# A change to a kernel

A Trainium2 kernel in Tile. Each change is traced through the code before it is run; then its result is given, and at the end why.

## The inputs

From the reference program:

~~~python
D_MODEL = 1024
BATCH = 1
SEQ = 1024
DEPTH = 1
LRU_HEADS = 16
LRU_HEAD_DIM = 64
D_LRU = LRU_HEADS * LRU_HEAD_DIM
SC_GROUPS = 8
SC_GROUP_DIM = 64
D_SC = SC_GROUPS * SC_GROUP_DIM
D_MIX = D_LRU + D_SC
D_IN = 2 * D_LRU + 3 * D_SC
LRU_CONV_WIDTH = 4
SC_CONV_WIDTH = 3
RG_C = 8.0
D_FF = 3 * D_MODEL
FFN_CONV_WIDTH = 3
EPS = 1e-6
MLA_HEADS = 4
QK_NOPE_DIM = 128
QK_ROPE_DIM = 64
QK_DIM = QK_NOPE_DIM + QK_ROPE_DIM
V_HEAD_DIM = 128
Q_LORA_RANK = 512
KV_LORA_RANK = 256
MLA_WIDTH = MLA_HEADS * V_HEAD_DIM
ROPE_THETA = 10000.0
Q_BLOCK = 128
POOL_WINDOWS = (2, 4, 8, 16)
POOL_GROUPS = len(POOL_WINDOWS)
POOL_WIDTH = D_MODEL - MLA_WIDTH
POOL_GROUP_DIM = POOL_WIDTH // POOL_GROUPS
MIX_WIDTH = MLA_WIDTH + POOL_WIDTH
IN_SPLITS = (Q_LORA_RANK, KV_LORA_RANK, QK_ROPE_DIM, MLA_WIDTH, POOL_WIDTH, POOL_WIDTH)
IN_WIDTH = sum(IN_SPLITS)
RMS_EPS = 1e-6
LN_EPS = 1e-5
_drawn_inputs = setup_inputs
def setup_inputs(seed=0):
    out = dict(first_inputs(seed))
    for name, value in second_inputs(seed + 1).items():
        if name != "x":
            out[name + "_2"] = value
    return out
def setup_inputs(seed=0):
    import zlib
    import numpy as np
    out = dict(_drawn_inputs(seed))
    spreads = {}
    factors = {'norm1_g': 3.446,
     'lru_ba': 8.0,
     'lru_bx': 8.0,
     'norm2_g': 5.073,
     'final_g': 2.819,
     'q_norm_g_2': 8.0,
     'kv_norm_g_2': 8.0,
     'pool_scale_2': 3.38,
     'ln_b_2': 2.869}
    for name, (base, spread) in spreads.items():
        noise = np.random.default_rng([zlib.crc32(name.encode()), seed]).standard_normal(out[name].shape)
        drawn = base * np.exp(spread * noise) if base else spread * noise
        out[name] = __import__('jax').numpy.asarray(drawn.astype(out[name].dtype))
    for name, factor in factors.items():
        out[name] = (out[name] * factor).astype(out[name].dtype)
    return out
~~~

## The kernel

This version passes the check below. Parts that the changes do not touch are left out, as marked.

~~~python
import math
from contextlib import ExitStack
import numpy as np
import concourse.bass as bass
import concourse.tile as tile
from concourse import mybir
from concourse._compat import with_exitstack
F32 = mybir.dt.float32
F32R = mybir.dt.float32r
BF16 = mybir.dt.bfloat16
I32 = mybir.dt.int32
AF = mybir.ActivationFunctionType
ALU = mybir.AluOpType
ADD, SUB, MUL, MAX = ALU.add, ALU.subtract, ALU.mult, ALU.max
PSUM = bass.MemoryType.PSUM
DRAM = bass.MemoryType.DRAM
P = 128
S = 1024
D = 1024
NT = 8
NU = 23
NU_LATE = 35
# ... lines 23 to 36 left out
def turn_parts(e):
    x = (2.0 ** e / (2 * math.pi)) % 1.0
    parts = []
    for s in (12, 24, 36):
        q = round(x * 2.0 ** s) / 2.0 ** s
        parts.append(q)
        x -= q
    return parts
@with_exitstack
def kernel_body(ctx: ExitStack, tc: tile.TileContext, I, out):
    nc = tc.nc
    V, A, G, PE, SY = nc.vector, nc.scalar, nc.gpsimd, nc.tensor, nc.sync
    cp = ctx.enter_context(tc.tile_pool(name="cp", bufs=1))
    dp = ctx.enter_context(tc.tile_pool(name="dp", bufs=1, space=DRAM))
    pools = {}
    def open_pool(nm, space=bass.MemoryType.SB):
        pools[nm] = tc.alloc_tile_pool(name=nm, bufs=1, space=space, reuse_waits="tile")
    def close_pool(nm):
        pools.pop(nm).release()
    count = [0]
    sizes = {"U": NU}
    def U(nm, dt=F32, shape=(P, 1024)):
        count[0] += 1
        return pools["u"].tile(list(shape), dt, name=f"{nm}_{count[0]}", tag="U", bufs=sizes["U"])
# ... lines 61 to 78 stand in the diff
    def f(ap):
        return ap.bitcast(F32)
    def split(src, nm, shape=(P, 1024), E=V):
        hi = U(nm + "h", F32R, shape)
        lo = U(nm + "l", F32R, shape)
        A.copy(hi, src)
        E.tensor_tensor(lo, src, f(hi), SUB)
        return hi, lo
    def products(ps, terms, first=True, last=True):
        n = len(terms)
        for j, (l, r) in enumerate(terms):
            PE.matmul(ps, lhsT=l, rhs=r, start=(first and j == 0), stop=(last and j == n - 1),
                      skip_group_check=not first)
    def three(l, r, li, ri):
        return [(l[0][li], r[0][ri]), (l[0][li], r[1][ri]), (l[1][li], r[0][ri])]
    cst = cp.tile([P, N_CST], F32, name="cst")
    ident = cst[:, 0:P]
# ... lines 96 to 101 left out
    sp8 = cp.tile([P, 8], F32, name="sp8")
    nsp8 = cp.tile([P, 8], F32, name="nsp8")
    open_pool("u")
# ... lines 105 to 111 stand in the diff
        SY.dma_start(t, ap.partition_broadcast(P))
        return t
    A.dma_start(cst, I["cst"])
# ... lines 115 to 121 left out
    def vec_load():
        r_lru = I["lru_conv_w"][0].rearrange("j (c p) -> (j c) p", p=P)
        SY.dma_start(rows[0:32, 0, :], r_lru)
        for j, nm in enumerate(("lru_conv_b", "lru_ba", "lru_bx", "lru_lambda")):
            dst, src = rows[32 + 8 * j:40 + 8 * j, 0, :], I[nm][0].rearrange("(c p) -> c p", p=P)
            if nm == "lru_bx":
                SY.dma_start(dst[:, 0:64], src[:, 64:128])
                SY.dma_start(dst[:, 64:128], src[:, 0:64])
            else:
                SY.dma_start(dst, src)
        SY.dma_start(rows[64:76, 0, :], I["sc_conv_w"][0].rearrange("j (c p) -> (j c) p", p=P))
        SY.dma_start(rows[76:80, 0, :], I["q_norm_g_2"].rearrange("(c p) -> c p", p=P))
        SY.dma_start(rows[80:82, 0, :], I["kv_norm_g_2"].rearrange("(c p) -> c p", p=P))
        SY.dma_start(rows[82:86, 0, :], I["pool_scale_2"].rearrange("(c p) -> c p", p=P))
        r_ffn = I["ffn_conv_w"][0].rearrange("j (c p) -> (j c) p", p=P)
# ... lines 137 to 143 stand in the diff
        A.copy(vec[:, 0:86], ps[:, 0:86])
        A.copy(fvec[:, 0:72], ps[:, 128:200])
        A.copy(fvec[:, 72:144], ps[:, 256:328])
# ... lines 147 to 150 left out
        A.activation(t[2], t[1], AF.Exp, scale=-1.0)
# ... lines 152 to 166 left out
    def vcol(k):
        return vec[:, k:k + 1]
# ... lines 169 to 172 left out
    def later(d, fn):
        due.setdefault(now[0] + d, []).append(fn)
    def tick():
        now[0] += 1
        for fn in due.pop(now[0], ()):
            fn()
    def drain():
        while due:
            tick()
    ORDER = (1, 6, 2, 7, 5, 4, 3)
    GROUP = {1: "x", 2: "x", 6: "y", 7: "y", 4: "y", 5: "z", 3: "z"}
    FIRST = (1, 6, 5)
    Hop = {}
    class Pair:
        def __init__(self, ap, c0, c1, nm, done):
# ... lines 188 to 222 stand in the diff
                self.ps[g] = PB(self.nm)
            w, h = self.op.pop(m), Hop[m]
            terms = []
            for k in range(4):
                terms += [(w[:, 0, k], h[:, 0, k]), (w[:, 0, k], h[:, 1, k]), (w[:, 1, k], h[:, 0, k])]
            products(self.ps[g], terms, m in FIRST, True)
        def evac(self, m):
            ps = self.ps[GROUP[m]]
            n0, n1 = slice(0, 512), slice(512, 1024)
            if m == 1:
                self.z = U(self.nm + "z"), U(self.nm + "z")
            za, zb = self.z
            if m == 1:
                A.copy(zb[:, n0], ps)
# ... lines 237 to 249 stand in the diff
                self.done(*z)
    class Pairs:
        AHEAD = 5
        def __init__(self, pairs):
            self.pairs = pairs
# ... lines 255 to 268 stand in the diff
                    p, m = self.prep_seq[0]
                    p.prep_hi(m)
                p, m = self.prep_seq[self.n_prep]
                p.prep_lo(m)
# ... lines 273 to 291 stand in the diff
                self.step()
                if self.n_prod == len(self.seq) - 4 and near_end is not None:
                    near_end()
            p, m = self.seq[-1]
            p.evac(m)
# ... lines 297 to 304 left out
    class Norm:
        def __init__(self, gB, inplace, keep):
            self.gB, self.inplace, self.keep, self.st, self.raw = gB, inplace, keep, {}, {}
            Hop.clear()
        def a(self, t):
            xn = U("xn")
            ss = small("ss", 4, 4)
            self.st[t] = (xn, ss)
            A.activation(xn, X[t], AF.Square, accum_out=ss[:, 0:1])
            A.activation(ss[:, 1:2], ss[:, 0:1], AF.Sqrt, scale=1.0 / D, bias=eps[:, 0:1])
            V.reciprocal(ss[:, 2:3], ss[:, 1:2])
            if self.keep is not None and not self.inplace:
                SY.dma_start(self.keep[t], X[t])
        def b(self, t, N=None):
            N = N or G
            xn, ss = self.st[t]
            inv, tmp, v = ss[:, 2:3], ss[:, 3:4], ss[:, 0:1]
            N.tensor_scalar(v, v, 1.0 / D, RMS_EPS, MUL, ADD)
            N.tensor_tensor(tmp, inv, v, MUL)
            N.tensor_tensor(tmp, tmp, inv, MUL)
            N.tensor_scalar(tmp, tmp, -0.5, 1.5, MUL, ADD)
            N.tensor_tensor(inv, tmp, inv, MUL)
            dst = X[t] if self.inplace else xn
            V.scalar_tensor_tensor(dst, X[t], inv, self.gB, MUL, MUL)
            if self.inplace:
                SY.dma_start(self.keep[t], dst)
# ... lines 331 to 342 stand in the diff
                A.copy(Hop[m][:, 0, :, sl], src)
                V.tensor_tensor(Hop[m][:, 1, :, sl], src, f(Hop[m][:, 0, :, sl]), SUB)
# ... lines 345 to 561 stand in the diff
    GY_d = [dp.tile([P, S], F32, name=f"GY{e}") for e in range(24)]
    R_d = [dp.tile([P, D], F32, name=f"R{t}") for t in range(NT)]
    R2_d = [dp.tile([P, D], F32, name=f"Q{t}") for t in range(NT)]
    gwt = {}
    LOW, HIGH = slice(0, 64), slice(64, 128)
    def gate_weights_load():
        t = gwt["raw"] = U("gates", F32, (P, 8, P))
        for nm, cols in (("lru_wa", (LOW, HIGH)), ("lru_wx", (HIGH, LOW))):
            w = I[nm][0].rearrange("(c two) i j -> two i c j", two=2)
            for rows_, half, col in zip((LOW, HIGH), (0, 1), cols):
                SY.dma_start(t[rows_, :, col], w[half])
    def stacked(src, rows_, hi, lo=None):
        other = HIGH if rows_ == LOW else LOW
        lo_t = hi if lo is None else lo
        A.copy(hi[rows_], src[rows_])
        V.tensor_tensor(lo_t[other], src[rows_], f(hi[rows_]), SUB)
        if lo is not None:
            A.copy(hi[other], src[rows_])
            V.tensor_tensor(lo[rows_], src[rows_], f(hi[rows_]), SUB)
    def store(dst, t):
        later(2, lambda: SY.dma_start(dst, t))
    def lru_pair(c):
        st = {}
        def conv_0(zx, zg):
            st["xc"] = U("xc")
            A.activation(st["xc"], zx, AF.Identity, bias=vcol(32 + c), scale=lw(3, c))
            gw = U("gw", F32R, (P, 4, P))
            for j, r in enumerate((LOW, HIGH)):
                stacked(gwt["raw"][:, c, :], r, gw[:, 2 * j], gw[:, 2 * j + 1])
            st["gw"] = gw
# ... lines 592 to 595 left out
            st["ge"] = zg
        def cut(j):
            t = U("xs", F32R)
# ... lines 599 to 617 stand in the diff
            a, b = st["a"], st["b"] = U("a"), U("b")
            A.activation(b, r, AF.Tanh, scale=sp8[:, c:c + 1])
            A.activation(a, r, AF.Exp, scale=nsp8[:, c:c + 1])
            A.activation(r, a, AF.Square)
            V.scalar_tensor_tensor(b, r, 1.0, b, ADD, MUL)
        def lru_3():
            A.activation(st["b"], st["b"], AF.Sqrt)
        def lru_4():
# ... lines 626 to 628 left out
            G.tensor_tensor(i, i, st.pop("ge"), MUL)
            store(Y_d[c], i)
            st.clear()
        def done(zx, zg):
            later(1, lambda: conv_0(zx, zg))
            later(2, lambda: (tap(zx, 1), gelu(zg)))
            later(3, lambda: tap(zx, 2))
# ... lines 636 to 646 stand in the diff
        st = {}
        def mul(zc, zs):
            V.tensor_tensor(zc, zc, zs, MUL)
            st["v"] = zc
        def tap_0():
            st["o"] = U("sco")
            A.activation(st["o"], st["v"], AF.Copy, scale=vcol(64 + 2 * 4 + c))
        def tap(j):
            o, v = st["o"], st["v"]
            V.scalar_tensor_tensor(o[:, j:], v[:, :S - j], vcol(64 + (2 - j) * 4 + c), o[:, j:], MUL, ADD)
# ... lines 657 to 663 left out
    def b_pair(c):
        def out(z, j):
            V.tensor_tensor(z, z, sc_t.pop(c + j), MUL)
            store(Y_d[8 + c + j], z)
        def done(z0, z1):
            later(1, lambda: out(z0, 0))
            later(2, lambda: out(z1, 1))
        return Pair(w_in, 2048 + c * P, 2048 + (c + 1) * P, f"wb{c}", done)
# ... lines 672 to 678 stand in the diff
    NF = 24
    def ff_pair(fi):
        st = {}
# ... lines 682 to 689 left out
        def mul():
            V.tensor_tensor(st["u"], st["u"], st["g"], MUL)
            store(GY_d[fi], st["u"])
            st.clear()
        def done(zg, zu):
            later(1, lambda: tap_0(zu, NF, "u"))
            later(2, lambda: (tap_0(zg, 0, "g"), tap(zu, NF, "u", 1)))
            later(3, lambda: tap(zu, NF, "u", 2))
            later(4, lambda: tap(zg, 0, "g", 1))
            later(5, lambda: tap(zg, 0, "g", 2))
            later(6, gelu)
# ... lines 701 to 707 stand in the diff
    GA_d = [dp.tile([P, S], F32, name=f"GA{h}") for h in range(4)]
    LQ_d = [dp.tile([P, S], F32, name=f"LQ{j}") for j in range(4)]
    LKV_d = [dp.tile([P, S], F32, name=f"LKV{j}") for j in range(2)]
    KR_d = dp.tile([P, S], F32, name="KR")
    pw_t = {}
    def pool_weights():
        t = U("pw", F32, (P, 4, P))
        SY.dma_start(t, I["pool_w_2"].rearrange("g c d -> c g d"))
        later(6, lambda: pw_t.update(w=split(t, "pw", (P, 4, P))))
    def pool_pair(g):
        st = {}
        def level(lvl):
            u, w = st["u"], 2 ** lvl
            if lvl == 0:
                src, o = u, U("us")
            else:
                src = st["o"]
                o = U("us")
            A.copy(o[:, 0:w], src[:, 0:w])
            V.tensor_tensor(o[:, w:], src[:, w:], src[:, :S - w], ADD)
            st["o"] = o
        def mean():
            o, u, w = st["o"], st["u"], 2 ** (g + 1)
            V.tensor_tensor(o[:, 0:w], o[:, 0:w], cst[:, 130:130 + w], MUL)
            V.tensor_scalar(o[:, w:], o[:, w:], 1.0 / w, None, MUL)
            V.tensor_tensor(o, o, u, SUB)
# ... lines 734 to 747 stand in the diff
            st["u"], st["gb"] = zu, zg
            later(1, lambda: A.activation(zg, zg, AF.Silu))
# ... lines 750 to 753 left out
            later(g + 6, product)
            later(g + 8, fin)
        return Pair(w_in2, 1344 + g * P, 1856 + g * P, f"wu{g}", done)
    def low_pair(store_d, j, c0, nm):
# ... lines 758 to 760 left out
        return Pair(w_in2, c0 + j * P, c0 + (j + 1) * P, nm, done)
# ... lines 762 to 771 left out
    def kr_load():
        raw = U("wkr", F32, (P, 8, P))
        src = w_in2[:, 768:832].rearrange("(k p) c -> p k c", p=P)
        SY.dma_start(raw[:, :, 0:64], src)
        SY.dma_start(raw[:, :, 64:128], src)
# ... lines 777 to 794 stand in the diff
    sd = dp.tile([32, S], F32, name="sin_d")
    nd = dp.tile([32, S], F32, name="nsin_d")
    def angles():
        pos = I["positions_2"]
# ... lines 799 to 804 left out
        for j, fn in enumerate(steps):
            later(4 + j, fn)
    def angles_2(pi, w, w2):
        ang, c, n, acc = (w[:, j, :] for j in range(4))
        q1, q2, fin, _ = (w2[:, j, :] for j in range(4))
# ... lines 810 to 814 left out
        steps.append(begin)
        def part(e, first):
            m = MAGIC * 2.0 ** e
            V.tensor_scalar(c, ang, m, None, ADD)
            V.tensor_scalar(c, c, m, None, SUB)
            V.tensor_tensor(ang, ang, c, SUB)
            V.tensor_scalar(n, c, 2.0 ** -e, None, MUL)
            ka, kb, kc = turn_parts(e)
            V.tensor_scalar(q1, n, ka, None, MUL)
            V.tensor_scalar(q2, q1, MAGIC, None, ADD)
            V.tensor_scalar(q2, q2, MAGIC, None, SUB)
            V.tensor_tensor(q1, q1, q2, SUB)
            V.scalar_tensor_tensor(q1, n, kb, q1, MUL, ADD)
            V.scalar_tensor_tensor(q1, n, kc, q1, MUL, ADD)
            if first:
                V.tensor_copy(acc, q1)
            else:
                V.tensor_tensor(acc, acc, q1, ADD)
        for e in (19, 7, -5):
            steps.append(lambda e=e: part(e, e == 19))
        def end():
            V.scalar_tensor_tensor(acc, ang, 1.0 / (2 * math.pi), acc, MUL, ADD)
            V.tensor_scalar(q2, acc, MAGIC, None, ADD)
            V.tensor_scalar(q2, q2, MAGIC, None, SUB)
            V.tensor_tensor(acc, acc, q2, SUB)
            V.tensor_scalar(n, acc, 0.25, None, ADD)
            V.tensor_scalar(q2, n, MAGIC, None, ADD)
            V.tensor_scalar(q2, q2, MAGIC, None, SUB)
            V.tensor_tensor(n, n, q2, SUB)
            TP = 2 * math.pi * (1 - 2.0 ** -22)
            A.activation(q1, acc, AF.Sin, scale=TP)
            A.activation(c, n, AF.Sin, scale=TP)
            V.tensor_scalar(fin, q1, -1.0, None, MUL)
        steps.append(end)
        def out():
            for q in range(4):
                sl = slice(32 * q, 32 * q + 32)
                SY.dma_start(cd[:, q * 256:(q + 1) * 256], c[sl, :])
                SY.dma_start(sd[:, q * 256:(q + 1) * 256], q1[sl, :])
                SY.dma_start(nd[:, q * 256:(q + 1) * 256], fin[sl, :])
        steps.append(out)
        return steps
    def start():
        for t in range(2):
            X[t] = U(f"x{t}")
            SY.dma_start(X[t], I["x"][0, t * P:(t + 1) * P, :])
        gB = g_bcast(I["norm1_g"][0, :], "g1")
        for t in range(2, 4):
            X[t] = U(f"x{t}")
            SY.dma_start(X[t], I["x"][0, t * P:(t + 1) * P, :])
        mix.load(2)
        for t in range(4, NT):
            X[t] = U(f"x{t}")
            SY.dma_start(X[t], I["x"][0, t * P:(t + 1) * P, :])
# ... lines 869 to 879 stand in the diff
    drain()
    out1.run(ffn, False, R_d)
    later(30, angles)
    ffn.run(out2.begin)
    drain()
    out2.run(second, True, R2_d)
    later(2, pool_weights)
    kr = {}
# ... lines 888 to 896 stand in the diff
    R3_d = [dp.tile([P, D], F32, name=f"RR{t}") for t in range(NT)]
    LQ, LKV, KR, GA = {}, {}, {}, {}
    QN, QT, KN, VV = {}, {}, {}, []
    w_uq = I["w_uq_2"].rearrange("(k p) c -> p k c", p=P)
    w_ukv = I["w_ukv_2"]
    def mm_rows(ps, y, w, t, halves=(0, 1)):
        for n in halves:
            terms = []
            li = (slice(None), slice(t * P, (t + 1) * P))
            ri = (slice(None), slice(n * 512, (n + 1) * 512))
            for e in range(len(y)):
                terms += three(y[e], w[e], li, ri)
            products(ps[:, n * 512:(n + 1) * 512], terms)
    def fetch(nm, src):
        t = U(nm)
        SY.dma_start(t, src)
        return t
    def low_norm(store, n, gk, width, nm):
# ... lines 915 to 920 left out
        parts = split(acc, nm)
        def sums():
            ps = PS("lss")
            for h in range(2):
                hs = slice(h * 512, (h + 1) * 512)
                products(ps[:, hs], [(ones_r, x[:, hs]) for x in parts])
            later(1, lambda: fin(ps))
# ... lines 928 to 992 left out
    def q_rope_load(p):
        raw = U("wqr", F32, (P, 4, P))
        for j in range(2):
            c0 = (2 * p + j) * 192 + 128
            SY.dma_start(raw[:, :, 64 * j:64 * j + 64], w_uq[:, :, c0:c0 + 64])
        return raw
    def q_rope(p, raw):
        w = split(raw, "wqr", (P, 4, P))
        ps = PS("qr")
        for n in range(2):
            terms = []
# ... lines 1004 to 1008 left out
    def q_rope_fin(a, b, p):
        hi, lo = split(rotate_2(a, b), "qr")
# ... lines 1011 to 1014 left out
    def q_nope_load(p):
        raw = U("wqn", F32, (P, 2, 4, P))
# ... lines 1017 to 1020 left out
    def q_nope(p, raw):
        w = split(raw, "wqn", (P, 2, 4, P))
        for j in range(2):
            ps = PS("qn")
            for n in range(2):
                terms = []
# ... lines 1027 to 1031 left out
    def keys_values():
        w = [split(t, "wkv") for t in wkv_raw]
        def kn(h):
            ps = PS("kn")
            for n in range(2):
                terms = []
# ... lines 1038 to 1043 left out
        for t2 in range(4):
# ... lines 1045 to 1047 left out
            for j in range(2):
                t = 2 * t2 + j
                terms = []
# ... lines 1051 to 1090 left out
    def attention(kn):
        N = 32
        sm_t, pt_t, ya, wo, Rt = {}, {}, {}, {}, {}
        def scores(n):
# ... lines 1095 to 1097 left out
            for b in range(2):
                ks = (slice(None), slice(b * 512, (b + 1) * 512))
                terms = three(QN[h], KN[h], qs, ks)
# ... lines 1101 to 1113 left out
        def turn(n):
            s, _ = sm_t.pop(n)
# ... lines 1116 to 1122 left out
            hi = pt[:, :, (n % 2) * P:(n % 2 + 1) * P]
            lo = pt[:, :, 256 + (n % 2) * P:256 + (n % 2 + 1) * P]
            A.copy(hi, v)
            V.tensor_tensor(lo, v, f(hi), SUB)
        def values(j):
# ... lines 1128 to 1130 left out
            terms = []
            for k in range(8):
                li = (slice(None), k, slice(h * P, (h + 1) * P))
                vh, vl = VV[0][li], VV[1][li]
                ph, pl = pt[:, k, 0:256], pt[:, k, 256:512]
# ... lines 1136 to 1148 left out
        for n in range(N + 3):
# ... lines 1150 to 1175 left out
            if n == N - 2:
                gB, bB = g_bcast(I["ln_g_2"][0, :], "lng"), g_bcast(I["ln_b_2"][0, :], "lnb")
# ... lines 1178 to 1181 left out
    def last_product(t, ya, wo, Rt, gB, bB):
# ... lines 1183 to 1186 left out
        last = t >= NT - 2
# ... lines 1188 to 1196 left out
        st = small("lst", 8, 2)
# ... lines 1198 to 1238 left out
    for nm in ("h", "u", "p"):
# ... lines 1240 to 1259 left out
~~~

## The check

Each version is built for the chip and then run in the instruction-level simulator with its race detector on. The run must end, and the outputs must be finite and agree with the reference within bounds. A version can fail by a data race, a semaphore race, a deadlock, NaN or inf, wrong values, a read of memory that it has not written, or a refusal by the build. The simulator fills memory that was never written with NaN and refuses most reads of bytes that still belong to an earlier tile. Tile gives a tile its slot at its first write; tiles of one tag take their slots in the order in which the code first writes them, while other ready work may be reordered; a deadlock over slots is found when the kernel is built.

## Change 1, to the kernel above

~~~diff
--- before.py
+++ after.py
@@ -61,18 +61,15 @@
     def HT(nm, dt=F32R, shape=(P, 8, 512)):
         count[0] += 1
         return pools["h"].tile(list(shape), dt, name=f"{nm}_{count[0]}", tag="H", bufs=4)
-    def HB(nm):
+    def HB(nm, shape=(P, 2, 4, 512)):
         count[0] += 1
-        return pools["b"].tile([P, 2, 4, 512], F32R, name=f"{nm}_{count[0]}", tag="HB", bufs=3)
-    def YR(nm):
-        count[0] += 1
-        return pools["b"].tile([P, 3, 1024], F32, name=f"{nm}_{count[0]}", tag="YR", bufs=4)
+        return pools["b"].tile(list(shape), F32R, name=f"{nm}_{count[0]}", tag="HB", bufs=3)
     def PS(nm):
         count[0] += 1
-        return pools["p"].tile([P, 1024], F32, name=f"{nm}_{count[0]}", tag="ps", bufs=sizes["PS"])
+        return pools["p"].tile([P, 1024], F32, name=f"{nm}_{count[0]}", tag="ps", bufs=4)
     def PB(nm):
         count[0] += 1
-        return pools["p"].tile([P, 512], F32, name=f"{nm}_{count[0]}", tag="pb", bufs=4)
+        return pools["p"].tile([P, 512], F32, name=f"{nm}_{count[0]}", tag="pb", bufs=8)
     def small(nm, w, bufs=1, dt=F32):
         count[0] += 1
         return cp.tile([P, w], dt, name=f"{nm}_{count[0]}", tag=nm, bufs=bufs)
@@ -105,7 +102,6 @@
     open_pool("h")
     open_pool("b")
     open_pool("p", PSUM)
-    sizes["PS"] = 2
     X = [None] * NT
     def g_bcast(ap, nm):
         t = U(nm)
@@ -137,7 +133,7 @@
         SY.dma_start(rows[0:72, 1, :], r_ffn[0:72, :])
         SY.dma_start(rows[0:72, 2, :], r_ffn[72:144, :])
     def vec_setup():
-        ps = PS("vecps")
+        ps = PB("vecps")
         PE.transpose(ps[:, 0:86], rows[0:86, 0, :], ident[0:86, 0:86])
         PE.transpose(ps[:, 128:200], rows[0:72, 1, :], ident[0:72, 0:72])
         PE.transpose(ps[:, 256:328], rows[0:72, 2, :], ident[0:72, 0:72])
@@ -188,35 +184,33 @@
             self.ap, self.cols, self.nm, self.done = ap, (c0, c1), nm, done
             self.op, self.ps = {}, {}
         def load(self):
-            self.raw = []
-            for j, c0 in enumerate(self.cols):
-                t = U(self.nm, F32, (P, 8, P))
-                SY.dma_start(t, self.ap[:, c0:c0 + P].rearrange("(k p) c -> p k c", p=P))
-                self.raw.append(t)
+            k0, k1 = (self.ap[j * 512:(j + 1) * 512, :] for j in range(2))
+            def quarter(half, j):
+                return half[:, self.cols[j]:self.cols[j] + P].rearrange("(k p) c -> p k c", p=P)
+            self.qa = quarter(k0, 0), quarter(k1, 0)
+            a = U(self.nm + "a", F32, (P, 2, 4, P))
+            SY.dma_start(a.rearrange("p h k c -> p (h k) c"),
+                         self.ap[:, self.cols[0]:self.cols[0] + P].rearrange("(k p) c -> p k c", p=P))
+            s = U(self.nm + "s", F32, (P, 2, 4, P))
+            SY.dma_start(s[:, 0], quarter(k0, 1))
+            SY.dma_start(s[:, 1], quarter(k0, 1))
+            b1 = U(self.nm + "b", F32, (P, 4, P))
+            SY.dma_start(b1, quarter(k1, 1))
+            self.src = {1: a[:, 0], 2: a[:, 1], 4: b1, 5: s[:, 0], 6: s[:, 0], 3: s[:, 0], 7: s[:, 1]}
+            self.sums = [lambda: G.dma_start(s[:, 0], quarter(k1, 1), accum_op=ADD),
+                         lambda: G.dma_start(s[:, 1], self.qa[0], accum_op=ADD)]
+        def sum(self):
+            for fn in self.sums:
+                fn()
         def prep_hi(self, m):
-            a, b = self.raw
-            a0, a1, b0, b1 = a[:, 0:4], a[:, 4:8], b[:, 0:4], b[:, 4:8]
-            if m == 6:
-                src = self.s2
-            else:
-                src = {1: a0, 2: a1, 7: a0, 5: b0, 4: b1, 3: a1}[m]
             t = U(self.nm + "op", F32R, (P, 2, 4, P))
-            A.copy(t[:, 0], src)
-            self.op[m] = t, src
+            A.copy(t[:, 0], self.src[m])
+            self.op[m] = t
         def prep_lo(self, m):
-            a, b = self.raw
-            a0, a1, b0, b1 = a[:, 0:4], a[:, 4:8], b[:, 0:4], b[:, 4:8]
-            t, src = self.op[m]
-            V.tensor_tensor(t[:, 1], src, f(t[:, 0]), SUB)
-            self.op[m] = t
-            if m == 1:
-                self.s2 = U("s2", F32, (P, 4, P))
-                G.tensor_tensor(a0, a0, b0, SUB)
-                G.tensor_tensor(self.s2, b1, a0, SUB)
-            elif m == 2:
-                G.tensor_tensor(a1, a1, self.s2, SUB)
-            elif m == 7:
-                G.tensor_tensor(b0, b0, b1, ADD)
+            t = self.op[m]
+            V.tensor_tensor(t[:, 1], self.src[m], f(t[:, 0]), SUB)
+            if m in (5, 6):
+                G.dma_start(self.src[m], self.qa[0 if m == 5 else 1], accum_op=ADD)
         def product(self, m):
             g = GROUP[m]
             if m in FIRST:
@@ -237,13 +231,13 @@
             elif m == 2:
                 A.copy(za[:, n0], ps)
             elif m == 6:
-                V.tensor_tensor(za[:, n1], ps, zb[:, n0], ADD)
+                V.tensor_tensor(za[:, n1], zb[:, n0], ps, SUB)
             elif m == 7:
-                V.tensor_tensor(zb[:, n1], ps, zb[:, n0], ADD)
+                V.tensor_tensor(zb[:, n1], ps, zb[:, n0], SUB)
             elif m == 5:
-                V.tensor_tensor(zb[:, n1], zb[:, n1], ps, ADD)
+                V.tensor_tensor(zb[:, n1], zb[:, n1], ps, SUB)
             elif m == 4:
-                V.tensor_tensor(zb[:, n0], zb[:, n0], ps, ADD)
+                V.tensor_tensor(zb[:, n0], ps, zb[:, n0], SUB)
             else:
                 V.tensor_tensor(za[:, n1], za[:, n1], ps, ADD)
                 z, self.z = self.z, None
@@ -255,14 +249,19 @@
             self.seq = [(p, m) for m in (1, 2) for p in pairs[:2]]
             self.seq += [(p, m) for m in (6, 7, 5, 4, 3) for p in pairs[:2]]
             self.seq += [(p, m) for p in pairs[2:] for m in ORDER]
-            self.prep_seq = [(p, m) for m in (1, 2) for p in pairs[:2]]
-            self.prep_seq += [(p, m) for m in (6, 7, 5, 4, 3) for p in pairs[:2]]
-            self.prep_seq += [(p, m) for p in pairs[2:] for m in (1, 2, 6, 7, 5, 4, 3)]
-            self.n_load, self.n_prep, self.n_prod, self.n_evac = 0, 0, 0, 0
+            early = (5, 1, 2, 6, 7, 4, 3)
+            self.prep_seq = [(p, m) for m in (1, 2, 5, 7, 6, 4, 3) for p in pairs[:2]]
+            self.prep_seq += [(p, m) for p in pairs[2:] for m in early]
+            self.n_load, self.n_sum, self.n_prep, self.n_prod, self.n_evac = 0, 0, 0, 0, 0
         def load(self, n):
             while self.n_load < min(n, len(self.pairs)):
                 self.pairs[self.n_load].load()
                 self.n_load += 1
+        def sums(self, n):
+            self.load(n)
+            while self.n_sum < min(n, len(self.pairs)):
+                self.pairs[self.n_sum].sum()
+                self.n_sum += 1
         def prep(self, n):
             while self.n_prep < min(n, len(self.prep_seq)):
                 if self.n_prep == 0:
@@ -273,19 +272,22 @@
                 self.n_prep += 1
                 if self.n_prep < len(self.prep_seq):
                     p, m = self.prep_seq[self.n_prep]
-                    self.load(self.pairs.index(p) + 1)
+                    if m not in (1, 2, 4):
+                        self.sums(self.pairs.index(p) + 1)
                     p.prep_hi(m)
         def step(self):
             g = self.n_prod
             self.load(g // 7 + 3)
-            self.prep(g + self.AHEAD)
-            p, m = self.seq[g]
-            p.product(m)
-            self.n_prod += 1
+            if g >= 3:
+                self.sums((g - 3) // 7 + 3)
             while self.n_evac < g:
                 p, m = self.seq[self.n_evac]
                 p.evac(m)
                 self.n_evac += 1
+            p, m = self.seq[g]
+            self.prep(g + self.AHEAD)
+            p.product(m)
+            self.n_prod += 1
             tick()
         def run(self, near_end=None):
             while self.n_prod < len(self.seq):
@@ -331,12 +333,14 @@
             self.st[t] = dst
         def T(self, t):
             src = self.st.pop(t)
-            ps = PS("T")
-            for k in range(8):
-                PE.transpose(ps[:, k * P:(k + 1) * P], src[:, k * P:(k + 1) * P], ident)
             X[t] = None
-            v = ps.rearrange("p (k t) -> p k t", k=8)
-            v1, v2 = v[:, 0:4], v[:, 4:8]
+            v = []
+            for h in range(2):
+                ps = PB("T")
+                for k in range(4):
+                    c = 4 * h + k
+                    PE.transpose(ps[:, k * P:(k + 1) * P], src[:, c * P:(c + 1) * P], ident)
+                v.append(ps.rearrange("p (k t) -> p k t", k=4))
             j = t % 4
             sl = slice(j * P, (j + 1) * P)
             def parts(m, src):
@@ -345,217 +349,111 @@
             if t == 0:
                 Hop[1], Hop[2] = HB("B11"), HB("B21")
             if t < 4:
-                self.raw[j] = U("hraw", F32, (P, 8, P))
-                parts(1, v1)
-                parts(2, v2)
-                A.copy(self.raw[j], v)
+                self.raw[j] = U("hraw", F32, (P, 2, 4, P))
+                for h in range(2):
+                    parts(1 + h, v[h])
+                    A.copy(self.raw[j][:, h], v[h])
                 return
             if t == 4:
                 Hop[6] = HB("T2")
                 Hop[5], Hop[7], Hop[4], Hop[3] = HT2("T1"), HT2("T3"), HT2("T4"), HT2("B22")
             r = self.raw.pop(j)
-            r1, r2 = r[:, 0:4], r[:, 4:8]
-            q = U("hraw2", F32, (P, 8, P))
-            q1, q2 = q[:, 0:4], q[:, 4:8]
-            A.copy(q, v)
-            V.tensor_tensor(r1, v1, r1, SUB)
-            G.tensor_tensor(q1, q2, q1, SUB)
-            parts(3, v2)
-            parts(5, r1)
-            V.tensor_tensor(q2, v2, r1, SUB)
-            parts(6, q2)
-            G.tensor_tensor(r2, r2, q2, SUB)
-            parts(7, q1)
-            parts(4, r2)
+            q = U("hsum", F32, (P, 2, 4, P))
+            V.tensor_tensor(q[:, 0], r[:, 0], v[0], SUB)
+            V.tensor_tensor(q[:, 1], v[1], q[:, 0], ADD)
+            parts(3, v[1])
+            for h in range(2):
+                V.tensor_tensor(r[:, h], r[:, h], q[:, 1], SUB)
+            parts(5, q[:, 0])
+            parts(6, q[:, 1])
+            parts(7, r[:, 0])
+            parts(4, r[:, 1])
     def HT2(nm):
         return HT(nm, F32R, (P, 2, 4, 512))
-    def norm_first(norm, todo):
-        def more():
-            if todo:
-                todo.pop(0)()
-        more()
-        norm.a(0)
-        more()
-        norm.a(1)
-        norm.b(0)
-        more()
-        norm.a(2)
-        norm.b(1)
-        norm.T(0)
-        more()
-        norm.a(3)
-        norm.b(2)
-        norm.T(1)
-        more()
-        norm.b(3)
-        norm.T(2)
-        more()
-        norm.T(3)
-        while todo:
-            todo.pop(0)()
-    def norm_second(norm, pairs, early=0):
-        norm.a(4)
-        norm.a(5)
-        norm.b(4)
-        pairs.step()
-        norm.T(4)
-        norm.a(6)
-        norm.b(5)
-        pairs.step()
+    def transition(norm, pairs, tile_t):
+        for t in range(NT):
+            tile_t(t)
+            norm.a(t)
+            if t >= 1:
+                norm.b(t - 1)
+            if t >= 3:
+                norm.T(t - 3)
+            tick()
+        norm.b(7)
         norm.T(5)
-        norm.a(7)
-        norm.b(6)
         pairs.step()
         norm.T(6)
-        norm.b(7)
         pairs.step()
         norm.T(7)
-    ORDER2 = (1, 6, 2, 5, 3, 7, 4)
     class Rows:
-        def __init__(self, chunks, y_d, w_ap, x_src, gname):
-            self.chunks, self.y_d, self.w_ap, self.x_src = chunks, y_d, w_ap, x_src
-            self.st = [dict() for _ in chunks]
-            self.seq = [(c, m) for c in range(len(chunks)) for m in ORDER2]
-            self.n_prep = 0
-            self.gname = gname
-        def load_half(self, c, j):
-            es = self.chunks[c][3 * j:3 * j + 3]
-            s = self.st[c]
-            s[f"y{j}"] = YR("yraw")
-            s[f"w{j}"] = []
-            for k, e in enumerate(es):
-                SY.dma_start(s[f"y{j}"][:, k], self.y_d[e])
-            for k, e in enumerate(es):
-                t = U("wraw")
-                SY.dma_start(t, self.w_ap[e * P:(e + 1) * P, :])
-                s[f"w{j}"].append(t)
+        def __init__(self, es, y_d, w_ap, x_src, gname):
+            self.es, self.y_d, self.w_ap, self.x_src, self.gname = es, y_d, w_ap, x_src, gname
+            n = len(es)
+            self.chunks = [(i, i + 4) for i in range(0, n - 6, 4)]
+            i = self.chunks[-1][1]
+            self.chunks += [(i, n - 2), (n - 2, n)]
+            self.raw, self.op, self.n_load, self.n_prep = {}, {}, 0, 0
+        def load(self, n):
+            while self.n_load < min(n, len(self.es)):
+                i = self.n_load
+                e = self.es[i]
+                y, w = U("yraw"), U("wraw")
+                SY.dma_start(y, self.y_d[e])
+                SY.dma_start(w, self.w_ap[e * P:(e + 1) * P, :])
+                self.raw[i] = y, w
+                self.n_load += 1
         def prep(self, n):
-            while self.n_prep < min(n, len(self.seq)):
-                c, m = self.seq[self.n_prep]
+            while self.n_prep < min(n, len(self.es)):
+                i = self.n_prep
+                self.load(i + 1)
+                y, w = self.raw.pop(i)
+                j = len(self.es) - i
+                bank = HB if (j in (3, 4) or j > 4 and i % 7 < 3) else HT
+                s = bank("yw", shape=(P, 4, 1024))
+                for j, src in ((0, y), (2, w)):
+                    A.copy(s[:, j], src)
+                    V.tensor_tensor(s[:, j + 1], src, f(s[:, j]), SUB)
+                self.op[i] = [s[:, j] for j in range(4)]
                 self.n_prep += 1
-                s = self.st[c]
-                y0, y1 = s["y0"], s["y1"]
-                a0, a1 = y0[:, :, 0:512], y1[:, :, 0:512]
-                b0, b1 = y0[:, :, 512:1024], y1[:, :, 512:1024]
-                w0, w1 = s["w0"], s["w1"]
-                n0, n1 = slice(0, 512), slice(512, 1024)
-                left = {1: a0, 6: a0, 2: a1, 5: b0, 3: a1, 7: a0, 4: b1}[m]
-                t3 = s.get("t3")
-                right = {1: [w[:, n0] for w in w0], 6: [w[:, n0] for w in w0], 2: [w[:, n0] for w in w1],
-                         5: [w[:, n1] for w in w0], 3: [w[:, n1] for w in w1], 7: t3,
-                         4: [w[:, n0] for w in w1]}[m]
-                l, r = HT2("yop"), HT2("wop")
-                A.copy(l[:, 0, 0:3], left)
-                for k in range(3):
-                    A.copy(r[:, 0, k], right[k])
-                V.tensor_tensor(l[:, 1, 0:3], left, f(l[:, 0, 0:3]), SUB)
-                for k in range(3):
-                    V.tensor_tensor(r[:, 1, k], right[k], f(r[:, 0, k]), SUB)
-                s[m] = l, r
-                if m == 1:
-                    G.tensor_tensor(a0, a0, b0, SUB)
-                    G.tensor_tensor(a0, b1, a0, SUB)
-                    G.tensor_tensor(b0, b0, b1, ADD)
-                    ta, tb = U("t3", F32, (P, 2, 512)), U("t3", F32, (P, 2, 512))
-                    s["t3"] = [ta[:, 0], ta[:, 1], tb[:, 0]]
-                    for k in range(3):
-                        V.tensor_tensor(s["t3"][k], w1[k][:, n1], w0[k][:, n1], SUB)
-                        V.tensor_tensor(w0[k][:, n1], w0[k][:, n1], w0[k][:, n0], SUB)
-                        V.tensor_tensor(w0[k][:, n0], w1[k][:, n1], w0[k][:, n1], SUB)
-                elif m == 2:
-                    G.tensor_tensor(a1, a1, a0, SUB)
-                    G.tensor_tensor(a0, b1, a0, SUB)
-                    for k in range(3):
-                        G.tensor_tensor(w1[k][:, n0], w1[k][:, n0], w0[k][:, n0], SUB)
-        def product(self, c, m, u):
-            s = self.st[c]
-            g = GROUP[m]
-            if m in FIRST and u == 0:
-                if g == "y":
-                    s[g] = [PB("oy") for _ in range(4)]
-                else:
-                    ps = [PS("ox") for _ in range(2)]
-                    s[g] = [ps[j // 2][:, (j % 2) * 512:(j % 2 + 1) * 512] for j in range(4)]
-            l, r = s[m]
-            us = slice(u * P, (u + 1) * P)
-            terms = []
-            for k in range(3):
-                terms += [(l[:, 0, k, us], r[:, 0, k]), (l[:, 0, k, us], r[:, 1, k]), (l[:, 1, k, us], r[:, 0, k])]
-            products(s[g][u], terms, m in FIRST, True)
-        def evac(self, c, m, u):
-            s = self.st[c]
-            ps = s[GROUP[m]][u]
-            n0, n1 = slice(0, 512), slice(512, 1024)
-            def add(E, t, h, src):
-                E.tensor_tensor(X[t][:, h], X[t][:, h], src, ADD)
-            if m == 1:
-                if u == 0:
-                    s["s1"] = [U("s1", F32, (P, 2, 512)) for _ in range(2)]
-                A.copy(s["s1"][u // 2][:, u % 2], ps)
-                return
-            s1 = s["s1"][u // 2][:, u % 2]
-            if m == 6:
-                add(V, u, n1, ps)
-                add(G, u + 4, n1, s1)
-            elif m == 2:
-                add(V, u, n0, ps)
-                add(G, u, n1, s1)
-            elif m == 5:
-                add(V, u + 4, n1, ps)
-                add(G, u + 4, n0, s1)
-            elif m == 3:
-                add(V, u, n1, ps)
-            elif m == 7:
-                add(V, u + 4, n1, ps)
-            else:
-                add(V, u + 4, n0, ps)
-        def x_load(self, ts):
-            for t in ts:
+        def x_load(self):
+            for t in range(NT):
                 X[t] = U(f"x{t}")
                 SY.dma_start(X[t], self.x_src[t])
+        def tile(self, c, t):
+            lo, hi = self.chunks[c]
+            ts = slice(t * P, (t + 1) * P)
+            for n in range(2):
+                ns = slice(n * 512, (n + 1) * 512)
+                terms = []
+                for i in range(lo, hi):
+                    yh, yl, wh, wl = self.op[i]
+                    terms += [(yh[:, ts], wh[:, ns]), (yh[:, ts], wl[:, ns]), (yl[:, ts], wh[:, ns])]
+                ps = PB("o")
+                products(ps, terms)
+                V.tensor_tensor(X[t][:, ns], X[t][:, ns], ps, ADD)
         def begin(self):
-            close_pool("b")
-            open_pool("b")
-            self.load_half(0, 0)
-            self.load_half(0, 1)
-            self.x_load(range(NT))
+            self.load(3)
         def run(self, pairs, inplace, keep):
-            n = len(self.chunks)
-            for c in range(n):
-                last = c == n - 1
-                for i, m in enumerate(ORDER2[:5]):
-                    self.prep(7 * c + i + 2)
-                    if not last and i == 3:
-                        self.load_half(c + 1, 0)
-                    if last and i == 1:
-                        gB = g_bcast(self.gname, "gB")
+            self.prep(2)
+            self.x_load()
+            self.prep(4)
+            for c in range(len(self.chunks) - 1):
+                lo, hi = self.chunks[c]
+                nlo, nhi = self.chunks[c + 1]
+                self.load(nlo + 1)
+                if c == len(self.chunks) - 2:
+                    gB = g_bcast(self.gname, "gB")
+                for t in range(NT):
+                    self.tile(c, t)
+                    if t % 2 == 1:
+                        self.load(min(nhi, nlo + t // 2 + 2))
+                        self.prep(min(nhi, nlo + t // 2 + 1))
+                    if c == len(self.chunks) - 2 and t == 5:
                         pairs.load(2)
-                    for u in range(4):
-                        self.product(c, m, u)
-                        self.evac(c, m, u)
-                        tick()
-                if not last:
-                    for m in ORDER2[5:]:
-                        self.prep(7 * c + ORDER2.index(m) + 2)
-                        if m == 7:
-                            self.load_half(c + 1, 1)
-                        for u in range(4):
-                            self.product(c, m, u)
-                            self.evac(c, m, u)
-                            tick()
-                    continue
-                self.prep(7 * n)
-                close_pool("b")
-                open_pool("b")
-                pairs.prep(4)
-                norm = Norm(gB, inplace, keep)
-                def part(m, u):
-                    self.product(c, m, u)
-                    self.evac(c, m, u)
                     tick()
-                norm_first(norm, [lambda m=m, u=u: part(m, u) for m, u in
-                                  ((7, 0), (7, 1), (4, 0), (7, 2), (4, 1), (7, 3), (4, 2), (4, 3))])
-                norm_second(norm, pairs)
+                self.prep(nhi)
+            pairs.prep(4)
+            transition(Norm(gB, inplace, keep), pairs, lambda t: self.tile(len(self.chunks) - 1, t))
     w_in = I["w_in"][0]
     w_out = I["w_out"][0]
     Y_d = [dp.tile([P, S], F32, name=f"Y{e}") for e in range(12)]
@@ -599,19 +497,20 @@
             stacked(st["xc"], (LOW, HIGH)[j], t)
             st[f"xs{j}"] = t
         def gates():
-            st["pa"], st["pb"] = PS("pa"), PS("pb")
-            for j, ps in enumerate((st["pa"], st["pb"])):
+            st["ps"] = [[PB("ga"), PB("ga")] for _ in range(2)]
+            for j in range(2):
                 x = st.pop(f"xs{j}")
                 for n in range(2):
                     ns = slice(n * 512, (n + 1) * 512)
-                    products(ps[:, ns], [(st["gw"][:, 2 * j + part, :], x[:, ns]) for part in range(2)])
+                    products(st["ps"][j][n], [(st["gw"][:, 2 * j + part, :], x[:, ns]) for part in range(2)])
         def lru_1():
-            pa, pb = st["pa"], st["pb"]
             r, i = st["r"], st["i"] = U("r"), U("i")
-            A.activation(r[LOW], pa[LOW], AF.Sigmoid, bias=vcol(40 + c)[LOW])
-            A.activation(i[LOW], pa[HIGH], AF.Sigmoid, bias=vcol(48 + c)[HIGH])
-            A.activation(r[HIGH], pb[HIGH], AF.Sigmoid, bias=vcol(40 + c)[HIGH])
-            A.activation(i[HIGH], pb[LOW], AF.Sigmoid, bias=vcol(48 + c)[LOW])
+            for j, (own, other) in enumerate(((LOW, HIGH), (HIGH, LOW))):
+                for n in range(2):
+                    ns = slice(n * 512, (n + 1) * 512)
+                    ps = st["ps"][j][n]
+                    A.activation(r[own, ns], ps[own], AF.Sigmoid, bias=vcol(40 + c)[own])
+                    A.activation(i[own, ns], ps[other], AF.Sigmoid, bias=vcol(48 + c)[other])
             G.tensor_tensor(i, i, st.pop("xc"), MUL)
         def lru_2():
             r = st.pop("r")
@@ -636,11 +535,11 @@
             later(4, lambda: tap(zx, 3))
             later(5, lambda: cut(0))
             later(6, lambda: cut(1))
-            later(7, gates)
-            later(8, lru_1)
-            later(10, lru_2)
-            later(12, lru_3)
-            later(13, lru_4)
+            later(9, gates)
+            later(10, lru_1)
+            later(12, lru_2)
+            later(13, lru_3)
+            later(15, lru_4)
         return Pair(w_in, c * P, 1024 + c * P, f"wl{c}", done)
     sc_t = {}
     def sc_pair(c):
@@ -672,7 +571,7 @@
     order = "L0 S0 L1 S1 L2 B0 L3 S2 L4 S3 L5 B2 L6 L7"
     kinds = {"L": lru_pair, "S": sc_pair, "B": b_pair}
     mix = Pairs([kinds[w[0]](int(w[1:])) for w in order.split()])
-    out1 = Rows([[0, 1, 2, 8, 9, 3], [4, 5, 10, 11, 6, 7]], Y_d, w_out,
+    out1 = Rows([0, 1, 2, 8, 9, 3, 4, 5, 10, 11, 6, 7], Y_d, w_out,
                 [I["x"][0, t * P:(t + 1) * P, :] for t in range(NT)], I["norm2_g"][0, :])
     w_up = I["w_up"][0]
     w_down = I["w_down"][0]
@@ -701,7 +600,7 @@
             later(7, mul)
         return Pair(w_up, fi * P, (NF + fi) * P, f"wf{fi}", done)
     ffn = Pairs([ff_pair(fi) for fi in range(NF)])
-    out2 = Rows([list(range(6 * c, 6 * c + 6)) for c in range(4)], GY_d, w_down, R_d, I["final_g"])
+    out2 = Rows(list(range(NF)), GY_d, w_down, R_d, I["final_g"])
     w_in2 = I["w_in_2"]
     w_out2 = I["w_out_2"]
     YB_d = [dp.tile([P, S], F32, name=f"YB{g}") for g in range(4)]
@@ -734,14 +633,16 @@
         def cut():
             st["pl"] = split(st["o"], "pool")
         def product():
-            ps = st["ps"] = PS("pm")
+            st["ps"] = [PB("pm"), PB("pm")]
             cx = (slice(None), g, slice(None))
             for n in range(2):
                 ri = (slice(None), slice(n * 512, (n + 1) * 512))
-                products(ps[:, n * 512:(n + 1) * 512], three(pw_t["w"], st["pl"], cx, ri))
+                products(st["ps"][n], three(pw_t["w"], st["pl"], cx, ri))
         def fin():
             t = st["gb"]
-            V.scalar_tensor_tensor(t, st["ps"], vcol(82 + g), t, MUL, MUL)
+            for n in range(2):
+                ns = slice(n * 512, (n + 1) * 512)
+                V.scalar_tensor_tensor(t[:, ns], st["ps"][n], vcol(82 + g), t[:, ns], MUL, MUL)
             store(YB_d[g], t)
             st.clear()
         def done(zu, zg):
@@ -777,18 +678,27 @@
         return raw
     def kr_product(raw):
         w = split(raw, "wkr", (P, 8, P))
-        ps = [PB("kr"), PB("kr")]
+        ps = [PB("kr") for _ in range(3)]
         z = U("krz")
-        terms = [[], []]
-        for n, ms in enumerate((((1, 0), (2, 4)), ((5, 0), (1, 0), (3, 4)))):
-            for m, k0 in ms:
-                h = Hop[m]
-                for k in range(4):
-                    wh, wl = w[0][:, k0 + k], w[1][:, k0 + k]
-                    terms[n] += [(wh, h[:, 0, k]), (wh, h[:, 1, k]), (wl, h[:, 0, k])]
-            products(ps[n], terms[n])
-            A.copy(z[:, n * 512:(n + 1) * 512], ps[n])
-            tick()
+        n0, n1 = slice(0, 512), slice(512, 1024)
+        def part(ps, m, k0, first=True):
+            terms = []
+            for k in range(4):
+                wh, wl, h = w[0][:, k0 + k], w[1][:, k0 + k], Hop[m]
+                terms += [(wh, h[:, 0, k]), (wh, h[:, 1, k]), (wl, h[:, 0, k])]
+            products(ps, terms, first, True)
+        part(ps[0], 1, 0)
+        A.copy(z[:, n1], ps[0])
+        tick()
+        part(ps[1], 5, 0)
+        V.tensor_tensor(z[:, n1], z[:, n1], ps[1], SUB)
+        tick()
+        part(ps[0], 2, 4, False)
+        A.copy(z[:, n0], ps[0])
+        tick()
+        part(ps[2], 3, 4)
+        V.tensor_tensor(z[:, n1], z[:, n1], ps[2], ADD)
+        tick()
         SY.dma_start(KR_d, z)
     rot = {}
     cd = dp.tile([32, S], F32, name="cos_d")
@@ -869,11 +779,10 @@
         vec_load()
         gate_weights_load()
         norm = Norm(gB, False, None)
-        warm = PS("warm")
+        warm = PB("warm")
         for _ in range(WARM):
             PE.matmul(warm[:, 0:P], lhsT=ones, rhs=ones, start=True, stop=True)
-        norm_first(norm, [lambda: None] * 5 + [lambda: mix.prep(2), lambda: mix.prep(4)])
-        norm_second(norm, mix)
+        transition(norm, mix, lambda t: mix.prep(min(max(t - 3, 0), 4)))
     start()
     later(3, vec_setup)
     mix.run(out1.begin)
@@ -888,9 +797,9 @@
     second.run(lambda: kr.update(raw=kr_load()))
     kr_product(kr["raw"])
     drain()
-    for nm in ("b", "h", "u", "p"):
+    for nm in ("p", "b", "h", "u"):
         close_pool(nm)
-    sizes["U"], sizes["PS"] = NU_LATE, 4
+    sizes["U"] = NU_LATE
     open_pool("u")
     open_pool("h")
     open_pool("p", PSUM)
~~~

### Trace

1. The hunks in order:
 - Tile makers: `YR` is gone, `HB` takes a shape, tag `ps` has 4 bufs, tag `pb` has 8, and `sizes["PS"]` is dropped.
 - `vec_setup` takes `PB`.
 - `Pair.load/sum/prep_*` build the weight sums by accumulating DMAs in `s`.
 - `evac` has new operand orders and signs.
 - `Pairs` has a new prep order, `sums`, and evacuation before the product.
 - `Norm.T` uses two PB tiles and new token combinations.
 - `norm_first/second` become `transition`.
 - `Rows` drops the seven-product scheme for plain products from 16 KiB HB/HT tiles.
 - `gates`, `lru_1` and the pool product move to PB; the delays and `kr_product` change.
 - `start`, the pool closing order and the `out1/out2` arguments change.

2. PSUM banks. `[P, 512]` F32 is 2 KiB, one bank; `bufs=8` fills the 8 banks. A `ps` tile is two banks, and four of them fill 8. Both tags in one pool would need 16. In the early pool every printed former `PS` user (`vecps`, `T`, `ox`, `pa/pb`, `pm`, `warm`) now takes `PB`. Printed late users (`lss`, `qr`, `qn`, `kn`) take `PS` after `open_pool("p", PSUM)` is repeated. No printed line mixes them.

3. The bytes of HB and HT. `(P, 4, 1024)` F32R is 16 KiB, equal to `(P, 2, 4, 512)`, so the tags keep their slot size. Removing YR frees 4 x 12 KiB. Space does not grow.

4. Rows slots. For 12 entries the chunks are (0,4), (4,8), (8,10), (10,12). HB takes i = 0,1,2,7,8,9 (j = 4 and 3 for the last two), HT takes 3 to 6, 10 and 11. Can i = 7 block on i = 0? `self.prep(min(nhi, nlo + t // 2 + 1))` reaches 8 only at t = 7, after `self.tile(c, t)` has issued the last reads of 0. In `transition`, HB for B11/B21 is written at t = 3, when 7, 8 and 9 have been consumed by earlier chunks. The four HT tiles come in `T(4)` at t = 7, after `tile_t(7)` has read 10 and 11. That closes these slots. Tag U's 23 slots cannot be totalled from the printed lines.

5. Accumulating DMAs. `G.dma_start(..., accum_op=ADD)` issues from GpSimd, and the Trainium skill's DMA page ties accumulate to that path, so it is legal. Each repeated add goes to one tile region and its readers are tracked by Tile, which supplies the waits between the plain write, the adds and the reads. Could two accumulates overlap on `s[:, 0]`? They are dependent writes of one tile, so waited for.

6. Weight values. Name A0, A1 the k halves of column block 0 and B0, B1 those of block 1. `s[:, 0]` starts as B0 and adds B1: src 5 = B0+B1. `if m in (5, 6)` then adds `qa[0]`: src 6 = A0+B0+B1. After 6 it adds `qa[1]`: src 3 = A0+A1+B0+B1. `s[:, 1]` is B0+A0: src 7. The prep orders `(1, 2, 5, 7, 6, 4, 3)` and `(5, 1, 2, 6, 7, 4, 3)` both place 5 before 6 before 3, so each value is read at the right stage. `prep_hi(5)` is preceded by `sums`, since 5 is not in (1, 2, 4).

7. Token values. Let h00, h10 be the two D halves for tokens 0-511 and h01, h11 for tokens 512-1023. `q0 = r0 - v0` gives Hop 5 = h00-h01. `q1 = v1 + q0` gives Hop 6 = h00-h01+h11. `r[:, h] - q1` gives Hop 7 = h01-h11 and Hop 4 = h10-h11-h00+h01. Hop 3 = h11.

8. Do the evacuations give the four outputs? Groups accumulate: x is P1 then P1+P2; y is P6, P6+P7, then P6+P7+P4; z is P5 then P5+P3. Each evacuation precedes the next product.
 - m = 1, 2: zb[n0] = P1 and za[n0] = A0h00+A1h10, right.
 - za[n1] = P1 - P6 + P5 + P3. The A0 terms are h00-(h00-h01+h11)+h11 = h01; A1 gives h11; B0 and B1 give -(h00-h01+h11)+(h00-h01)+h11 = 0. Right.
 - zb[n0] at m = 4 is `ps - zb[n0]` = P6+P7+P4-P1. A0: (h00-h01+h11)+(h01-h11)-h00 = 0; B0: h00; B1: (h00-h01+h11)+(h10-h11-h00+h01) = h10. Right.

9. zb[n1] remains. At m = 7, `V.tensor_tensor(zb[:, n1], ps, zb[:, n0], ADD)` became `V.tensor_tensor(zb[:, n1], zb[:, n0], ps, SUB)`, which is P1-P6-P7. At m = 5, `zb[:, n1], zb[:, n1], ps, SUB` subtracts P5. The sum is P1-P6-P7-P5.
 - A0: h00-(h00-h01+h11)-(h01-h11) = 0, right.
 - B0: -(h00-h01+h11)-(h01-h11)-(h00-h01) = h01-2h00, where h01 is wanted.
 - B1: -(h00-h01+h11)-(h00-h01) = 2h01-2h00-h11, where h11 is wanted.

10. Could a later line restore it? m = 4 writes zb[n0] and m = 3 writes za[n1]; neither touches zb[n1] before `self.done(*z)`. A sign convention cannot rescue it either: m = 7 yields -(P6+P7-P1), and only the opposite sign combines with -P5 to give B0h01+B1h11. So the second output of every pair, tokens 512 to 1023, is wrong by terms as large as the value.

11. Remaining places. `kr_product`: z[n1] = K0h00-K0(h00-h01)+K1h11, right; z[n0] accumulates Hop 2 onto ps[0] with `first=False` after the Hop 1 copy, right. `gates`/`lru_1`: j = 0 reads LOW for r and HIGH for i, j = 1 the reverse, the same mapping as the removed lines. `Rows.tile` adds three split products per entry into X, a plain sum. The pool `fin` halves match its product halves.

12. Weighing: slots and banks close on the printed lines apart from the uncounted U tag. The riskiest certain item is the operand order at m = 7, which on every schedule gives a finite but wrong zb[n1] in mix, ffn and second pairs. The forecast is finite outputs that disagree with the reference.

Verdict before the run: it gives wrong values (chance of passing: 3 in 100).

### Result

The version passed the check. It also gave the right result on a Trainium2 chip.

## Why change 1 passed

A near version deadlocked:

~~~text
DeadlockException: Deadlock detected!
Tile wf0op_481_3488 (needed by I-3489, InstTensorCopy from kernel.py::207) is waiting for a slot of tag 'U' of pool 'u' (bufs=23); all of that tag's slots are held by gB_448_3324, wf0a_471_3442, wf0b_473_3447, wf0s_472_3444, wf1a_474_3449, wf1b_476_3454, wf1s_475_3451, wlh_457_3366, wlh_465_3406, wll_458_3367, wll_466_3407, x0_384_2788, x1_385_2790, x2_386_2792, x3_387_2794, x4_388_2796, x5_389_2798, x6_390_2800, x7_391_2802, ylh_455_3362, ylh_463_3402, yll_456_3363, yll_464_3403.
If the tiles on a line above must be live at the same time, raise bufs= for their tag or give some of them another tag.
[cut]
~~~

From that version to this one:

~~~diff
--- before.py
+++ after.py
@@ -408,12 +408,11 @@
                 self.load(i + 1)
                 y, w = self.raw.pop(i)
-                if i >= len(self.es) - 2:
-                    self.op[i] = [*split(y, "yl"), *split(w, "wl")]
-                else:
-                    s = HB("yw", (P, 4, 1024)) if i % 7 < 3 else HT("yw", F32R, (P, 4, 1024))
-                    for j, src in ((0, y), (2, w)):
-                        A.copy(s[:, j], src)
-                        V.tensor_tensor(s[:, j + 1], src, f(s[:, j]), SUB)
-                    self.op[i] = [s[:, j] for j in range(4)]
+                j = len(self.es) - i
+                bank = HB if (j in (3, 4) or j > 4 and i % 7 < 3) else HT
+                s = bank("yw", shape=(P, 4, 1024))
+                for j, src in ((0, y), (2, w)):
+                    A.copy(s[:, j], src)
+                    V.tensor_tensor(s[:, j + 1], src, f(s[:, j]), SUB)
+                self.op[i] = [s[:, j] for j in range(4)]
                 self.n_prep += 1
         def x_load(self):
~~~

The easiest place to break is tag `U` (23 slots) where `out1.run` calls `pairs.prep(4)` before `transition`. At that point the eight X tiles, `gB` and six raw weight tiles of two pairs are live.

The near version also kept its last two split entries in `U`: two each of `yl` hi, `yl` lo, `wl` hi and `wl` lo, eight tiles. The message lists exactly 1 + 6 + 8 + 8 = 23 holders. Those eight are last read by `self.tile(len(self.chunks) - 1, t)` inside `transition`, after `pairs.prep(4)`; `wf0op` waits for a slot before it.

This version sends those entries to HT through `bank = HB if (j in (3, 4) or j > 4 and i % 7 < 3) else HT`, so 15 of the named tiles remain. With 12 entries, i = 10 and 11 take the HT slots of 3 and 4, used by earlier chunks; T1, T3, T4 and B22 come in `T(4)` at t = 7, after `tile_t(7)`. With 24, i = 22 and 23 displace 13 and 17, also used earlier.

The rule, slots given at first write in code order, comes from the stated check; the message names the tile that waits and the tiles that hold the slots. The build found the near version's deadlock, so no program reached a chip.

The trace in hindsight. Step 9 went wrong. It took the m = 7 result as `V.tensor_tensor(zb[:, n1], zb[:, n0], ps, SUB)`, P1-P6-P7. The added line is `V.tensor_tensor(zb[:, n1], ps, zb[:, n0], SUB)`: the quotation copied the operand order of m = 6. With it, zb[n1] is P6+P7-P1, and after m = 5 P6+P7-P1-P5. A0 cancels; B0 gives h00-(h00-h01) = h01; B1 gives (h00-h01+h11)-(h00-h01) = h11. That is the wanted block. Rereading the line would have shown it, and step 8's zb[n0] check already used the same sum P6+P7-P1 in that sign.

Step 10 falls with it: no sign convention needs rescuing, and step 12's certain fault does not exist in the passing version. Step 4 gave up on `U`, although the live tiles at `pairs.prep(4)` can be listed from printed lines, and ran only the 12-entry `Rows`, not the 24.

To carry over. When a sign scheme for block products changes, recopy each changed operand order from the diff before expanding the sums. When operands move between slot tags, list what is live at the next first write of each tag that comes before their last reader.
